# A change to a kernel

A Trainium2 kernel in Tile. Each change is traced through the code before it is run; then its result is given, and at the end why.

## The inputs

From the reference program:

~~~python
D_MODEL = 1024
BATCH = 1
SEQ = 1024
DEPTH = 2
N_MIXERS = 2
N_MLA_LAYERS = (DEPTH + 1) // 2
N_DIFF_LAYERS = DEPTH // 2
MLA_NOPE = 128
MLA_ROPE = 64
MLA_V = 128
MLA_HEADS = D_MODEL // MLA_V
MLA_Q_LORA = 384
MLA_KV_LORA = 256
MLA_ROPE_THETA = 10000.0
DIFF_HEAD_DIM = 64
DIFF_HEADS = D_MODEL // (2 * DIFF_HEAD_DIM)
DIFF_ROT_DIM = DIFF_HEAD_DIM // 4
ROPE_THETA = 500000.0
D_FF = 4 * D_MODEL
Q_BLOCK = 128
DEEPNORM_ALPHA = (2 * DEPTH) ** 0.25
DEEPNORM_BETA = (8 * DEPTH) ** -0.25
LN_EPS = 1e-5
RMS_EPS = 1e-6
kernel_name = "hybrid_mla_diffattn_deepnorm"
_drawn_inputs = setup_inputs
def setup_inputs(seed: int = 0) -> dict:
    key = jax.random.key(seed)
    ks = jax.random.split(key, 24)
    f32 = jnp.float32
    nrm = lambda k, shape, scale: jax.random.normal(k, shape, f32) * scale
    na, nd, L = N_MLA_LAYERS, N_DIFF_LAYERS, DEPTH
    x = jax.random.normal(ks[0], (BATCH, SEQ, D_MODEL), f32)
    offsets = jax.random.randint(ks[1], (BATCH, 1), 0, 4096, dtype=jnp.int32)
    positions = (jnp.arange(SEQ, dtype=jnp.int32)[None, :] + offsets).astype(jnp.int32)
    return {
        "x": x,
        "positions": positions,
        "ln_mix_g": 1.0 + nrm(ks[2], (L, D_MODEL), 0.02),
        "ln_mix_b": nrm(ks[3], (L, D_MODEL), 0.02),
        "mla_w_dq": nrm(ks[4], (na, D_MODEL, MLA_Q_LORA), D_MODEL ** -0.5),
        "mla_q_norm": 1.0 + nrm(ks[5], (na, MLA_Q_LORA), 0.02),
        "mla_w_uq": nrm(ks[6], (na, MLA_Q_LORA, MLA_HEADS * (MLA_NOPE + MLA_ROPE)), MLA_Q_LORA ** -0.5),
        "mla_w_dkv": nrm(ks[7], (na, D_MODEL, MLA_KV_LORA + MLA_ROPE), D_MODEL ** -0.5),
        "mla_kv_norm": 1.0 + nrm(ks[8], (na, MLA_KV_LORA), 0.02),
        "mla_w_ukv": nrm(ks[9], (na, MLA_KV_LORA, MLA_HEADS * (MLA_NOPE + MLA_V)), MLA_KV_LORA ** -0.5),
        "mla_w_o": nrm(ks[10], (na, MLA_HEADS * MLA_V, D_MODEL), DEEPNORM_BETA * (MLA_HEADS * MLA_V) ** -0.5),
        "diff_w_qkv": nrm(ks[11], (nd, D_MODEL, 3 * DIFF_HEADS * 2 * DIFF_HEAD_DIM), D_MODEL ** -0.5),
        "diff_lambda_q1": nrm(ks[12], (nd, DIFF_HEAD_DIM), 0.1),
        "diff_lambda_k1": nrm(ks[13], (nd, DIFF_HEAD_DIM), 0.1),
        "diff_lambda_q2": nrm(ks[14], (nd, DIFF_HEAD_DIM), 0.1),
        "diff_lambda_k2": nrm(ks[15], (nd, DIFF_HEAD_DIM), 0.1),
        "diff_subln": 1.0 + nrm(ks[16], (nd, 2 * DIFF_HEAD_DIM), 0.02),
        "diff_w_o": nrm(ks[17], (nd, DIFF_HEADS * 2 * DIFF_HEAD_DIM, D_MODEL), DEEPNORM_BETA * D_MODEL ** -0.5),
        "ln_ffn_g": 1.0 + nrm(ks[18], (L, D_MODEL), 0.02),
        "ln_ffn_b": nrm(ks[19], (L, D_MODEL), 0.02),
        "ffn_w_up": nrm(ks[20], (L, D_MODEL, D_FF), D_MODEL ** -0.5),
        "ffn_w_down": nrm(ks[21], (L, D_FF, D_MODEL), DEEPNORM_BETA * D_FF ** -0.5),
    }
def setup_inputs(seed=0):
    import zlib
    import numpy as np
    out = dict(_drawn_inputs(seed))
    spreads = {}
    factors = {'mla_q_norm': 8.0,
     'mla_kv_norm': 8.0,
     'diff_lambda_q1': 3.893,
     'diff_lambda_q2': 8.0,
     'diff_lambda_k2': 3.407,
     'diff_subln': 65.557}
    for name, (base, spread) in spreads.items():
        noise = np.random.default_rng([zlib.crc32(name.encode()), seed]).standard_normal(out[name].shape)
        drawn = base * np.exp(spread * noise) if base else spread * noise
        out[name] = __import__('jax').numpy.asarray(drawn.astype(out[name].dtype))
    for name, factor in factors.items():
        out[name] = (out[name] * factor).astype(out[name].dtype)
    return out
~~~

## The kernel

This version passes the check below.

~~~python
import math
from contextlib import ExitStack
import numpy as np
import concourse.bass as bass
import concourse.tile as tile
from concourse import mybir
from concourse.masks import make_identity
from concourse._compat import with_exitstack
F32 = mybir.dt.float32
F32R = mybir.dt.float32r
BF16 = mybir.dt.bfloat16
F16 = mybir.dt.float16
I32 = mybir.dt.int32
AF = mybir.ActivationFunctionType
ALU = mybir.AluOpType
AX = mybir.AxisListType
DRAM = bass.MemoryType.DRAM
PSUM = bass.MemoryType.PSUM
P = 128
S = 1024
D = 1024
NT = S // P
KT = D // P
H = 8
DFF = 4096
NF = DFF // P
QL = 384
KVL = 256
RP = 64
MLA_SCALE = (128 + 64) ** -0.5
DIFF_SCALE = 64 ** -0.5
ALPHA = 4 ** 0.25
LAMBDA_INIT = 0.8 - 0.6 * math.exp(-0.3)
LN_EPS = 1e-5
RMS_EPS = 1e-6
NEG = -1e30
MAGIC = 12582912.0
P_SCALE = 2.0 ** 15
MLA_LEAD = 0.35
MLA_LAG = 1
LAST_UNITS = [0, 1, 2, 3]
OUT_TILES = list(range(8))
DIFF_LEAD = 0.5
DIFF_LAG = 1
TWO_PI_PARTS = []
_rest = 2 * math.pi
for _ in range(3):
    _e = math.floor(math.log2(_rest)) - 7
    _c = math.floor(_rest / 2.0 ** _e) * 2.0 ** _e
    TWO_PI_PARTS.append(_c)
    _rest -= _c
TWO_PI_PARTS.append(float(np.float32(_rest)))
PI_IN = 3.1415925
def inv_freq_table():
    cols = []
    for d, theta in ((64, 10000.0), (16, 500000.0)):
        e = -(np.arange(0, d, 2, dtype=np.float32) / np.float32(d))
        cols.append((np.float64(theta) ** e.astype(np.float64)).astype(np.float32))
    return np.concatenate(cols)[None, :]
@with_exitstack
def trunk(ctx: ExitStack, tc: tile.TileContext, a: dict, inv_freq: bass.AP, out: bass.AP):
    nc = tc.nc
    ctx.enter_context(nc.allow_non_contiguous_dma(reason="weight column blocks"))
    def pool(name, bufs=1, **kw):
        return tc.tile_pool(name=name, bufs=bufs, **kw)
    def phase_pool(stack, name, bufs=1, side="left"):
        return stack.enter_context(pool(name, bufs, side=side, reuse_waits="tile"))
    cp = ctx.enter_context(pool("const"))
    xtp = ctx.enter_context(pool("xt", 8))
    wp = ctx.enter_context(pool("w"))
    sm = ctx.enter_context(pool("small", 4))
    dram = ctx.enter_context(pool("dram", 1, space=DRAM))
    ps = ctx.enter_context(pool("ps", 2, space=PSUM))
    def ps_wide(name):
        return ps.tile([P, 1024], F32, tag="s", name=name)
    def ps_tp(name):
        return ps.tile([P, 512], F32, tag="tp", name=name)
    def ps_mm(name):
        return ps.tile([P, 512], F32, tag="mm", name=name)
    def f(t):
        return t.bitcast(F32)
    ident = cp.tile([P, P], F32, name="ident")
    make_identity(nc, ident)
    ident_r = cp.tile([P, P], F32R, name="ident_r")
    nc.vector.tensor_copy(out=ident_r, in_=ident)
    ident_b = cp.tile([P, P], BF16, name="ident_b")
    nc.vector.tensor_copy(out=ident_b, in_=ident)
    mask_b = cp.tile([P, P], BF16, name="mask_b")
    nc.gpsimd.memset(mask_b, 0.0)
    nc.gpsimd.affine_select(
        out=mask_b, in_=mask_b, pattern=[[-1, P]], compare_op=ALU.is_ge, fill=NEG, base=0, channel_multiplier=1
    )
    def consts(name, values):
        t = cp.tile([P, len(values)], F32, name=name)
        for n, v in enumerate(values):
            nc.vector.memset(t[:, n : n + 1], v)
        return t
    eps_t = consts("eps_t", [LN_EPS, RMS_EPS])
    def bcast(src, n, name, p_, tag):
        t = p_.tile([P, n], F32, name=name, tag=tag)
        nc.gpsimd.dma_start(out=t, in_=src.to_broadcast([P, n]))
        return t
    def split(hi, lo, src):
        nc.scalar.copy(out=hi, in_=src)
        nc.vector.tensor_tensor(out=lo, in0=src, in1=f(hi), op=ALU.subtract)
    def rstd_of(ssq, inv_n, eps, name):
        y = sm.tile([P, 1], F32, tag="rs_y", name=f"y_{name}")
        r = sm.tile([P, 1], F32, tag="rs_r", name=f"r_{name}")
        t = sm.tile([P, 1], F32, tag="rs_t", name=f"t_{name}")
        nc.vector.tensor_scalar(out=y, in0=ssq, scalar1=inv_n, scalar2=eps, op0=ALU.mult, op1=ALU.add)
        nc.scalar.activation(t, y, AF.Ln)
        nc.scalar.activation(r, t, AF.Exp, scale=-0.5)
        nc.vector.scalar_tensor_tensor(out=t, in0=r, scalar=y, in1=r, op0=ALU.mult, op1=ALU.mult)
        nc.vector.tensor_scalar(out=t, in0=t, scalar1=-0.5, scalar2=1.5, op0=ALU.mult, op1=ALU.add)
        nc.vector.tensor_tensor(out=r, in0=r, in1=t, op=ALU.mult)
        return r
    def load_split(src, dims, name, hi=None, lo=None, p_=None, tag="ws", bufs=6):
        raw = wp.tile([P] + dims, F32, tag="raw", name=f"{name}_raw", bufs=3)
        if isinstance(src, list):
            for n, part in enumerate(src):
                nc.sync.dma_start(out=raw[:, n], in_=part)
        else:
            nc.sync.dma_start(out=raw, in_=src)
        if hi is None:
            hi = p_.tile([P] + dims, F32R, tag=tag, name=f"{name}_hi", bufs=bufs)
            lo = p_.tile([P] + dims, F32R, tag=tag, name=f"{name}_lo", bufs=bufs)
        split(hi, lo, raw)
        return hi, lo
    def mm3(dst, terms, first=True, last=True):
        n = len(terms)
        for m, (l, r) in enumerate(terms):
            nc.tensor.matmul(dst, l, r, start=first and m == 0, stop=last and m == n - 1)
    def p3(lh, ll, rh, rl):
        return [(lh, rh), (lh, rl), (ll, rh)]
    def new_xt(c, nm):
        return [
            [xtp.tile([P, 4, 512], F32R, tag="xt", name=f"xt_{nm}{c}{hf}{w}") for w in "hl"] for hf in range(2)
        ]
    def transpose_in(src, xt_c, ii, nm):
        for hf in range(2):
            pt = ps_tp(f"tp_{nm}{hf}").rearrange("p (k q) -> p k q", k=4)
            for k in range(4):
                kk = hf * 4 + k
                nc.tensor.transpose(out=pt[:, k, :], in_=src[:, kk * P : (kk + 1) * P], identity=ident)
            hi, lo = xt_c[hf]
            split(hi[:, :, ii * P : (ii + 1) * P], lo[:, :, ii * P : (ii + 1) * P], pt)
    def xs(xt, kk, i0, n):
        c = i0 // 512
        hi, lo = xt[c][kk // 4]
        o = i0 % 512
        return hi[:, kk % 4, o : o + n], lo[:, kk % 4, o : o + n]
    def residual(xrow, y, scale, nm):
        n = sm.tile([P, 1], F32, tag="rsum", name=f"rsum_{nm}")
        nc.vector.scalar_tensor_tensor(
            out=xrow, in0=xrow, scalar=scale, in1=y, op0=ALU.mult, op1=ALU.add, accum_out=n
        )
        nc.vector.tensor_scalar(out=n, in0=n, scalar1=-1.0 / D, scalar2=None, op0=ALU.mult)
        return n
    def ln_stats(xrow, nmean, junk, nm):
        ssq = sm.tile([P, 1], F32, tag="lnsq", name=f"lnsq_{nm}")
        nc.scalar.activation(junk, xrow, AF.Square, bias=nmean, accum_out=ssq)
        return rstd_of(ssq, 1.0 / D, LN_EPS, f"ln_{nm}")
    def ln_apply(dst, xrow, nmean, r, g, b, done=None):
        w = D // 2 if done else D
        for c0 in range(0, D, w):
            c = slice(c0, c0 + w)
            nc.vector.scalar_tensor_tensor(
                out=dst[:, c], in0=xrow[:, c], scalar=nmean, in1=g[:, c], op0=ALU.add, op1=ALU.mult
            )
            nc.vector.scalar_tensor_tensor(
                out=dst[:, c], in0=dst[:, c], scalar=r, in1=b[:, c], op0=ALU.mult, op1=ALU.add
            )
            if done:
                done(c)
    def out_proj(layer, w_o, x_src, nm, stack):
        wo, st = {}, {}
        order = [3, 4, 5, 6, 7, 0, 1, 2]
        def weights(k):
            src = w_o[k * P : (k + 1) * P, :]
            if 3 <= k < 7:
                t = xtp.tile([P, 2, D], F32R, tag="xt", name=f"wo{nm}{k}")
                wo[k] = load_split(src, [D], f"wo{nm}{k}", hi=t[:, 0, :], lo=t[:, 1, :])
            else:
                if not st:
                    st["op"] = phase_pool(stack, f"op{nm}", side="right")
                wo[k] = load_split(src, [D], f"wo{nm}{k}", p_=st["op"], tag="wo", bufs=8)
        def tile_steps(i, x_t, p_=None, bufs=4):
            t = {}
            def start():
                ot = wp.tile([P, H, P], F32, tag="raw", name=f"ot{nm}{i}", bufs=3)
                nc.sync.dma_start(out=ot, in_=ot_d[layer, :, :, i * P : (i + 1) * P].rearrange("h p q -> p h q"))
                t["x"] = x_t()
                nc.sync.dma_start(out=t["x"], in_=x_src[i * P : (i + 1) * P, :])
                for hf in range(2):
                    hl = [
                        (p_ or st["op"]).tile([P, 4, P], F32R, tag="ot", name=f"ot{w}{nm}{i}{hf}", bufs=bufs)
                        for w in "hl"
                    ]
                    split(*hl, ot[:, hf * 4 : hf * 4 + 4, :])
                    t[hf] = hl
            def products(k):
                if k == order[0]:
                    t["y"] = ps_wide(f"o{nm}{i}")
                lh, ll = (w[:, k % 4, :] for w in t[k // 4])
                for nh in range(2):
                    ns = slice(nh * 512, (nh + 1) * 512)
                    mm3(t["y"][:, ns], p3(lh, ll, wo[k][0][:, ns], wo[k][1][:, ns]), first=k == order[0], last=k == order[-1])
            def end():
                nmean = residual(t["x"], t["y"], ALPHA, f"m{nm}{i}")
                st[i] = t["x"], nmean, ln_stats(t["x"], nmean, t["y"], f"m{nm}{i}")
            return [(0.1, start)] + [(1.3, lambda k=k: products(k)) for k in order] + [(0.1, end)]
        return weights, tile_steps, st
    ot_d = dram.tile([2, H, P, S], F32, name="ot_d")
    x1_d = dram.tile([S, D], F32, name="x1_d")
    NFR = 40
    trig_s = cp.tile([P, NT, NFR], F32, name="trig_s")
    trig_c = cp.tile([P, NT, NFR], F32, name="trig_c")
    pos_i = cp.tile([P, NT], I32, name="pos_i")
    nc.gpsimd.dma_start(out=pos_i, in_=a["positions"].rearrange("o (i p) -> p (o i)", p=P))
    pos_f = cp.tile([P, NT], F32, name="pos_f")
    frq = bcast(inv_freq, NFR, "frq", cp, "frq")
    def make_trig():
        tmp = wp.tile([P, 3, NT, NFR], F32, tag="raw", name="trig_tmp", bufs=3)
        ang, n, r = tmp[:, 0], tmp[:, 1], tmp[:, 2]
        nc.vector.tensor_copy(out=pos_f, in_=pos_i)
        nc.vector.tensor_tensor(
            out=ang,
            in0=pos_f.unsqueeze(2).to_broadcast([P, NT, NFR]),
            in1=frq.unsqueeze(1).to_broadcast([P, NT, NFR]),
            op=ALU.mult,
        )
        for shift, dst in ((0.0, trig_s), (0.25, trig_c)):
            nc.vector.tensor_scalar(
                out=n, in0=ang, scalar1=1.0 / (2 * math.pi), scalar2=shift, op0=ALU.mult, op1=ALU.add
            )
            nc.vector.tensor_scalar(out=n, in0=n, scalar1=MAGIC, scalar2=None, op0=ALU.add)
            nc.vector.tensor_scalar(out=n, in0=n, scalar1=-MAGIC, scalar2=None, op0=ALU.add)
            src = ang
            for c in TWO_PI_PARTS:
                nc.vector.scalar_tensor_tensor(out=r, in0=n, scalar=-c, in1=src, op0=ALU.mult, op1=ALU.add)
                src = r
            if shift:
                nc.vector.tensor_scalar(out=r, in0=r, scalar1=math.pi / 2, scalar2=None, op0=ALU.add)
            nc.vector.tensor_scalar(out=r, in0=r, scalar1=PI_IN, scalar2=-PI_IN, op0=ALU.min, op1=ALU.max)
            sin_ins = nc.scalar.activation(dst, r, AF.Sin)
        with tc.issue_after(sin_ins.ins):
            nc.scalar.preload_act_table_set("natural_log_exp_and_others")
    def softmax_exp(sps, nk, p_, nm, bufs):
        nmx = sm.tile([P, 1], F32, tag="nmx", name=f"nmx_{nm}")
        nc.vector.tensor_reduce(out=nmx, in_=sps[:, :nk], axis=AX.X, op=ALU.max, negate=True)
        pe = p_.tile([P, 1024], F32, tag="p", name=f"p_{nm}", bufs=bufs) if p_ else sps
        sume = sm.tile([P, 1], F32, tag="sume", name=f"sume_{nm}")
        nc.scalar.activation(pe[:, :nk], sps[:, :nk], AF.Exp, bias=nmx, accum_out=sume)
        rec = sm.tile([P, 1], F32, tag="rec", name=f"rec_{nm}")
        nc.vector.reciprocal(rec, sume)
        return pe, sume, rec
    def scores(sps, i, pairs):
        nk = (i + 1) * P
        for c0 in range(0, nk, 512):
            n = max(256, min(512, nk - c0))
            dst = sps[:, c0 : c0 + n]
            diag = c0 <= i * P < c0 + 512
            for m, (q_, k_) in enumerate(pairs):
                nc.tensor.matmul(dst, q_, k_(c0 // 512, n), start=m == 0, stop=m == len(pairs) - 1)
                if m == 0 and diag:
                    nc.tensor.matmul(sps[:, i * P : (i + 1) * P], ident_b, mask_b, start=False, stop=False)
    def weights_out(pe, scale, i, pts, key, p_, nm, tag, bufs):
        nk = (i + 1) * P
        nj = i + 1 + (i + 1) % 2
        ph = p_.tile([P, 2 * S], F16, tag=tag, name=f"ph{nm}", bufs=bufs)
        if i % 2 == 0:
            pts[key] = p_.tile([P, 2, 2 * nj, P], F16, tag=f"pt16{i}", name=f"pt16{nm}")
            nc.gpsimd.memset(ph[:, : 2 * nj * P].rearrange("q (w n) -> q w n", w=2)[:, :, nk : nk + P], 0.0)
        hi, lo = ph[:, :nk], ph[:, nj * P : nj * P + nk]
        nc.scalar.mul(hi, pe[:, :nk], scale)
        nc.vector.scalar_tensor_tensor(
            out=lo, in0=pe[:, :nk], scalar=scale, in1=hi, op0=ALU.mult, op1=ALU.subtract
        )
        nc.sync.dma_start(
            out=pts[key][:, i % 2],
            in_=ph[:, : 2 * nj * P].rearrange("q (a k) -> q a k", k=P),
            transpose=True,
        )
    def pv_steps(u, tile_of, v_of, p_, nm, bufs, finish):
        st = {}
        nj = 2 * u + 2
        def widened(jj):
            if jj == 0:
                st["p"] = tile_of().rearrange("k t (w j) q -> k w j t q", w=2)
            hi = p_.tile([P, 2, 2, P], F32R, tag="pt", name=f"pth_{nm}_{jj}", bufs=bufs)
            lo = p_.tile([P, 2, 2, P], F32R, tag="pt", name=f"ptl_{nm}_{jj}", bufs=bufs)
            nc.scalar.copy(out=hi, in_=st["p"][:, 0, 2 * jj : 2 * jj + 2])
            nc.scalar.copy(out=lo, in_=st["p"][:, 1, 2 * jj : 2 * jj + 2])
            st[jj] = [t.rearrange("k j t q -> k j (t q)") for t in (hi, lo)]
        def product(jj):
            if jj == 0:
                st["av"] = ps_mm(f"av_{nm}")[:, :256]
            hi, lo = st.pop(jj)
            for j2 in range(2):
                j = 2 * jj + j2
                vh, vl = v_of(j)
                mm3(st["av"], p3(vh, vl, hi[:, j2, :], lo[:, j2, :]), first=j == 0, last=j == nj - 1)
            if jj == u:
                finish(st["av"])
        steps = [(0.0, lambda: widened(0))]
        for jj in range(u + 1):
            if jj < u:
                steps.append((0.0, lambda jj=jj: widened(jj + 1)))
            steps.append((1.3, lambda jj=jj: product(jj)))
        return steps
    def merge(main, fill, lead=1.0):
        tm = sum(c for c, _ in main) or 1.0
        tf = sum(c for c, _ in fill) or 1.0
        dm = df = 0.0
        out_, m, n = [], 0, 0
        while m < len(main) or n < len(fill):
            if n < len(fill) and (m == len(main) or df / tf * lead <= dm / tm):
                df += fill[n][0]
                out_.append(fill[n])
                n += 1
            else:
                dm += main[m][0]
                out_.append(main[m])
                m += 1
        return out_
    def attention(score_steps, value_steps, filler, s_lead, lag=0):
        def unit(n):
            h, u = divmod(n, 4)
            return h, LAST_UNITS[u] if h == H - 1 else u
        def unit_scores(n):
            h, u = unit(n)
            return score_steps(h, 2 * u) + score_steps(h, 2 * u + 1) if h < H else []
        for n in range(-1, 4 * H + lag):
            values = value_steps(*unit(n - lag)) if n >= lag else []
            fill = filler(*divmod(n, 4)) if n < 4 * H else filler(H - 1, n - 4 * H + 4)
            for _, step in merge(merge(values, unit_scores(n + 1), s_lead), fill):
                step()
    op_stack = ExitStack()
    with ExitStack() as ml:
        ws = phase_pool(ml, "mla_ws")
        kp = phase_pool(ml, "mla_k")
        kA = kp.tile([P, S], F32R, name="kA")
        kB = kp.tile([P, S], F32R, name="kB")
        cT_stack = ExitStack()
        mp = phase_pool(cT_stack, "mla", side="right")
        cT = [mp.tile([P, 5, S], F32R, name=f"cT_{w}") for w in "hl"]
        with ExitStack() as mas:
            ma = phase_pool(mas, "mla_a")
            xt = [new_xt(c, "a") for c in range(2)]
            def load_x(i):
                xn = wp.tile([P, D], F32, tag="raw", name=f"xin_{i}", bufs=3)
                nc.sync.dma_start(out=xn, in_=a["x"][0, i * P : (i + 1) * P, :])
                transpose_in(xn, xt[i // 4], i % 4, f"xin{i}")
            load_x(0)
            make_trig()
            wdq, wdkv = [], []
            for nm, wt, wd in (("mla_w_dq", wdq, QL), ("mla_w_dkv", wdkv, KVL + RP)):
                for k in range(0, KT, 2):
                    src = a[nm][0, k * P : (k + 2) * P, :].rearrange("(k p) n -> p k n", p=P)
                    in_ws = nm == "mla_w_dq" and k < 4
                    hl = load_split(
                        src,
                        [2, wd],
                        f"{nm}{k}",
                        p_=ws if in_ws else ma,
                        tag="ws" if in_ws else nm,
                        bufs=4 if nm == "mla_w_dq" else 8,
                    )
                    wt.append(hl)
                load_x(1 if nm == "mla_w_dq" else 2)
            g_bc = ma.tile([P, QL + KVL], F32, name="g_bc")
            nc.gpsimd.dma_start(out=g_bc[:, :QL], in_=a["mla_q_norm"].to_broadcast([P, QL]))
            nc.gpsimd.dma_start(out=g_bc[:, QL:], in_=a["mla_kv_norm"].to_broadcast([P, KVL]))
            nc.vector.tensor_scalar(
                out=g_bc[:, :QL], in0=g_bc[:, :QL], scalar1=MLA_SCALE, scalar2=None, op0=ALU.mult
            )
            def down_proj(i):
                if i + 3 < NT:
                    load_x(i + 3)
                cn = ma.tile([P, 640], F32, tag="cn", name=f"cn_{i}", bufs=2)
                pkv = None
                for nm, wt, wd, o, nn in (("q", wdq, QL, 0, QL), ("kv", wdkv, KVL + RP, QL, KVL)):
                    pd = ps_mm(f"d{nm}_{i}")[:, :wd]
                    for k in range(KT):
                        xh, xl = xs(xt, k, i * P, P)
                        wh, wl = (t[:, k % 2, :] for t in wt[k // 2])
                        mm3(pd, p3(xh, xl, wh, wl), first=k == 0, last=k == KT - 1)
                    ssq = sm.tile([P, 1], F32, tag="ssq", name=f"ssq{nm}_{i}")
                    nc.scalar.activation(cn[:, o : o + nn], pd[:, :nn], AF.Square, accum_out=ssq)
                    r = rstd_of(ssq, 1.0 / nn, RMS_EPS, f"{nm}{i}")
                    nc.vector.scalar_tensor_tensor(
                        out=cn[:, o : o + nn],
                        in0=pd[:, :nn],
                        scalar=r,
                        in1=g_bc[:, o : o + nn],
                        op0=ALU.mult,
                        op1=ALU.mult,
                    )
                    pkv = pd
                kr = ma.tile([P, RP], F32, tag="kr", name=f"kr_{i}", bufs=2)
                tmp = ma.tile([P, 4, 32], F32, tag="ktmp", name=f"ktmp_{i}", bufs=2)
                x1, x2 = pkv[:, KVL : KVL + 32], pkv[:, KVL + 32 : KVL + 64]
                cs, sn = trig_c[:, i, :32], trig_s[:, i, :32]
                nc.vector.tensor_tensor(out=tmp[:, 0, :], in0=x1, in1=cs, op=ALU.mult)
                nc.vector.tensor_tensor(out=tmp[:, 1, :], in0=x2, in1=sn, op=ALU.mult)
                nc.vector.tensor_tensor(out=tmp[:, 2, :], in0=x2, in1=cs, op=ALU.mult)
                nc.vector.tensor_tensor(out=tmp[:, 3, :], in0=x1, in1=sn, op=ALU.mult)
                nc.gpsimd.tensor_tensor(out=kr[:, :32], in0=tmp[:, 0, :], in1=tmp[:, 1, :], op=ALU.subtract)
                nc.gpsimd.tensor_tensor(out=kr[:, 32:], in0=tmp[:, 2, :], in1=tmp[:, 3, :], op=ALU.add)
                z = ma.tile([P, 3, RP], F32R, tag="kz", name=f"kz_{i}", bufs=2)
                nc.scalar.copy(out=z[:, 0, :], in_=kr)
                nc.vector.tensor_tensor(out=z[:, 1, :], in0=kr, in1=f(z[:, 0, :]), op=ALU.subtract)
                nc.scalar.copy(out=z[:, 2, :], in_=f(z[:, 0, :]))
                return cn, z
            def down_transposed(i, cn, z):
                pt = ps_tp(f"kt{i}")
                for k, dst in ((0, kA), (1, kB)):
                    nc.tensor.transpose(
                        out=pt[:, k * P : (k + 1) * P].bitcast(F32R),
                        in_=z[:, k : k + 2, :].rearrange("p a r -> p (a r)"),
                        identity=ident_r,
                    )
                    nc.scalar.copy(out=dst[:, i * P : (i + 1) * P], in_=pt[:, k * P : (k + 1) * P])
                for k0, nb in ((0, 3), (3, 2)):
                    pt = ps_tp(f"ct{i}_{k0}").rearrange("p (k q) -> p k q", k=4)
                    for k in range(nb):
                        nc.tensor.transpose(
                            out=pt[:, k, :], in_=cn[:, (k0 + k) * P : (k0 + k + 1) * P], identity=ident
                        )
                    sl = (slice(None), slice(k0, k0 + nb), slice(i * P, (i + 1) * P))
                    split(cT[0][sl], cT[1][sl], pt[:, :nb, :])
            prev = None
            for i in range(NT):
                cur = down_proj(i)
                if prev:
                    down_transposed(i - 1, *prev)
                prev = cur
            down_transposed(NT - 1, *prev)
        ah = phase_pool(ml, "mla_h")
        wuq = a["mla_w_uq"][0].rearrange("(k p) (h r) -> p k h r", p=P, h=H)
        wukv = a["mla_w_ukv"][0].rearrange("(k p) n -> p k n", p=P)
        P_BUFS, PT_BUFS = 3, 4
        qr = {}
        vv = {}
        qn, kn = {}, {}
        wq, wk = {}, {}
        pts = {}
        def rope_steps(half):
            st = {}
            def start():
                st["w"] = load_split(
                    [wuq[:, k, 4 * half : 4 * half + 4, 128:192] for k in range(3)], [3, 4, RP], f"wuqr{half}", p_=ws, bufs=4
                )
                for g in (2 * half, 2 * half + 1):
                    qr[g] = xtp.tile([P, 2, S], F32R, tag="xt", name=f"qr_{g}")
            def tile_(i):
                pq = ps_mm(f"qr{half}_{i}")[:, :256]
                tk = slice(i * P, (i + 1) * P)
                for k in range(3):
                    wh, wl = (t[:, k].rearrange("p h r -> p (h r)") for t in st["w"])
                    mm3(pq, p3(cT[0][:, k, tk], cT[1][:, k, tk], wh, wl), first=k == 0, last=k == 2)
                pq = pq.rearrange("p (h r) -> p h r", h=4)
                x1, x2 = pq[:, :, :32], pq[:, :, 32:]
                cs = trig_c[:, i, :32].unsqueeze(1).to_broadcast([P, 4, 32])
                sn = trig_s[:, i, :32].unsqueeze(1).to_broadcast([P, 4, 32])
                tmp = ah.tile([P, 4, 4, 32], F32, tag="pt", name=f"qtmp{half}_{i}", bufs=PT_BUFS)
                nc.vector.tensor_tensor(out=tmp[:, 0], in0=x1, in1=cs, op=ALU.mult)
                nc.vector.tensor_tensor(out=tmp[:, 1], in0=x2, in1=sn, op=ALU.mult)
                nc.vector.tensor_tensor(out=tmp[:, 2], in0=x2, in1=cs, op=ALU.mult)
                nc.vector.tensor_tensor(out=tmp[:, 3], in0=x1, in1=sn, op=ALU.mult)
                nc.gpsimd.tensor_tensor(out=tmp[:, 0], in0=tmp[:, 0], in1=tmp[:, 1], op=ALU.subtract)
                nc.gpsimd.tensor_tensor(out=tmp[:, 2], in0=tmp[:, 2], in1=tmp[:, 3], op=ALU.add)
                z = ah.tile([P, 4, 2, 2, 32], F32R, tag="pt", name=f"qz{half}_{i}", bufs=PT_BUFS)
                for part, src in ((0, tmp[:, 0]), (1, tmp[:, 2])):
                    nc.scalar.copy(out=z[:, :, 0, part, :], in_=src)
                    nc.vector.tensor_tensor(
                        out=z[:, :, 1, part, :], in0=src, in1=f(z[:, :, 0, part, :]), op=ALU.subtract
                    )
                zf = z.rearrange("p h w a r -> p h (w a r)")
                pt = ps_tp(f"qt{half}_{i}").rearrange("p (k q) -> p k q", k=4)
                for k in range(4):
                    nc.tensor.transpose(out=pt[:, k, :].bitcast(F32R), in_=zf[:, k, :], identity=ident_r)
                nc.vector.tensor_copy(out=qr[2 * half][:, :, tk], in_=pt[:, 0:2, :])
                nc.scalar.copy(out=qr[2 * half + 1][:, :, tk], in_=pt[:, 2:4, :])
            return [(0.1, start)] + [(1.0, lambda i=i: tile_(i)) for i in range(NT)]
        def proj_steps(h):
            g, hh = divmod(h, 2)
            def load():
                wq[g] = load_split([wuq[:, k, 2 * g : 2 * g + 2, :128] for k in range(3)], [3, 2, P], f"wuq{g}", p_=ws, bufs=4)
                wk[g] = load_split(wukv[:, :, g * 512 : (g + 1) * 512], [2, 512], f"wukv{g}", p_=ws, tag="wukv", bufs=2)
                for h2 in (2 * g, 2 * g + 1):
                    vv[h2] = xtp.tile([P, 2, NT, P], F32R, tag="xt", name=f"v{h2}")
            def value(i):
                vwh, vwl = (t.rearrange("p k (h r) -> p k h r", h=2)[:, :, :, 128:] for t in wk[g])
                pv = ps_mm(f"v{g}_{i}").rearrange("p (j h n) -> p j h n", j=2, h=2)
                for j in range(2):
                    tk = slice((i + j) * P, (i + j + 1) * P)
                    for k in range(2):
                        mm3(
                            pv[:, j],
                            p3(cT[0][:, 3 + k, tk], cT[1][:, 3 + k, tk], vwh[:, k], vwl[:, k]),
                            first=k == 0,
                            last=k == 1,
                        )
                for h2 in range(2):
                    t = vv[2 * g + h2]
                    split(t[:, 0, i : i + 2, :], t[:, 1, i : i + 2, :], pv[:, :, h2, :])
            def alloc():
                qn[h] = xtp.tile([P, 2, S], F32R, tag="xt", name=f"qn{h}")
                kn[h] = {}
            def chunk(c, dst_h, dst_l, w, off, nk, nm):
                ck = slice(c * 512, (c + 1) * 512)
                pq = ps_mm(f"{nm}{h}_{c}")
                for k in range(nk):
                    mm3(
                        pq,
                        p3(w[0](k), w[1](k), cT[0][:, off + k, ck], cT[1][:, off + k, ck]),
                        first=k == 0,
                        last=k == nk - 1,
                    )
                split(dst_h, dst_l, pq)
            def keys(c):
                t_ = ah.tile([P, 2, 512], F32R, tag="kn", name=f"kn{h}_{c}", bufs=3)
                kn[h][c] = t_
                chunk(c, t_[:, 0], t_[:, 1], [lambda k, t=t: t[:, k, hh * 256 : hh * 256 + P] for t in wk[g]], 3, 2, "kn")
            def queries(c):
                ck = slice(c * 512, (c + 1) * 512)
                chunk(c, qn[h][:, 0, ck], qn[h][:, 1, ck], [lambda k, t=t: t[:, k, hh, :] for t in wq[g]], 0, 3, "qn")
            return load, alloc, keys, queries, value
        def mla_score(h, i):
            return [(1.1 * (i // 4 + 1), lambda: mla_score_tile(h, i))]
        def mla_score_tile(h, i):
            g, hh = divmod(h, 2)
            q_ = slice(i * P, (i + 1) * P)
            nk = (i + 1) * P
            sps = ps_tp(f"s{h}_{i}") if i < 4 and h not in (0, 2) else ps_wide(f"s{h}_{i}")
            qh, ql = qn[h][:, 0, q_], qn[h][:, 1, q_]
            kh, kl = (lambda c, n, w=w: kn[h][c][:, w, :n] for w in range(2))
            ka, kb = (lambda c, n, t=t: t[:, c * 512 : c * 512 + n] for t in (kA, kB))
            qrh = qr[g][:, hh, q_]
            scores(sps, i, [(qh, kh), (qh, kl), (ql, kh), (qrh, ka), (qrh, kb)])
            pe, _, rec = softmax_exp(sps, nk, None, f"{h}_{i}", 0)
            nc.vector.tensor_scalar(out=rec, in0=rec, scalar1=P_SCALE, scalar2=None, op0=ALU.mult)
            weights_out(pe, rec, i, pts, (h, i // 2), ah, f"{h}_{i}", "p", P_BUFS)
        def mla_value(h, u):
            def finish(av):
                ob = sm.tile([P, 256], F32, tag="ob", name=f"ob{h}_{u}", bufs=2)
                nc.scalar.mul(ob, av, 1.0 / P_SCALE)
                nc.sync.dma_start(out=ot_d[0, h, :, u * 256 : (u + 1) * 256], in_=ob)
            return pv_steps(
                u,
                lambda: pts.pop((h, u)),
                lambda j: (vv[h][:, 0, j, :], vv[h][:, 1, j, :]),
                ah,
                f"{h}_{u}",
                PT_BUFS,
                finish,
            )
        proj, done = {}, set()
        def mla_filler(h, u):
            if (h, u) in done:
                return []
            done.add((h, u))
            if h == H - 1:
                return last_filler(u)
            if u == 3:
                h += 1
                _, _, keys, queries, value = proj[h]
                steps = [(1.3, lambda: keys(1)), (2.0, lambda: queries(1))]
                return steps + ([(1.3, lambda i=i: value(i)) for i in (0, 2)] if h % 2 == 0 else [])
            if u == 0:
                return [(1.3, lambda i=i: proj[h][4](i)) for i in (4, 6)] if h % 2 == 0 else []
            if u == 1:
                return rope_steps(1) if h == 2 else []
            proj[h + 1] = load, alloc, keys, queries, value = proj_steps(h + 1)
            steps = [(0.1, load)] if h % 2 else []
            return steps + [(0.0, alloc), (1.3, lambda: keys(0)), (2.0, lambda: queries(0))]
        wo_load, o_steps, o_state = out_proj(0, a["mla_w_o"][0], a["x"][0], "A", op_stack)
        early = {}
        def last_filler(u):
            if u < 3:
                steps = [(0.1, cT_stack.close)] if u == 0 else []
                return steps + [(0.1, lambda k=k: wo_load(k)) for k in ((7, 0, 1), (2, 3, 4), (5, 6))[u]]
            def x_t(i):
                if i == 0:
                    early["x"] = xtp.tile([P, 2, D], F32, tag="xt", name="x_early")
                return early["x"][:, i]
            return o_steps(OUT_TILES[u - 3], lambda: x_t(u - 3)) if u - 3 < 2 else []
        first = mla_filler(-1, 2) + mla_filler(-1, 3) + mla_filler(0, 0)
        for _, step in merge(rope_steps(0), first):
            step()
        attention(mla_score, mla_value, mla_filler, MLA_LEAD, MLA_LAG)
    def mixer_out_and_ffn(layer, o_steps, st, n_early, op_stack, ffn_dst, nm):
        with ExitStack() as fs:
            ws = phase_pool(fs, f"ws{nm}")
            fp = phase_pool(fs, f"ffn{nm}")
            X = [fp.tile([P, D], F32, name=f"X{nm}{i}") for i in range(NT)]
            gb = {}
            xt = [None, None]
            def to_xt(dst, i, w):
                if dst[i // 4] is None:
                    dst[i // 4] = new_xt(i // 4, f"{w}{nm}")
                transpose_in(X[i], dst[i // 4], i % 4, f"{w}{nm}{i}")
            with ExitStack() as os_:
                for key in ("g", "b"):
                    gb["m" + key] = bcast(a[f"ln_mix_{key}"][layer : layer + 1, :], D, f"lnm{key}{nm}", fp, key)
                op3 = phase_pool(os_, f"ot{nm}")
                for n, i in enumerate(OUT_TILES):
                    if n >= n_early:
                        for _, step in o_steps(i, lambda i=i: X[i], op3, 6):
                            step()
                    xrow, nmean, r = st[i]
                    ln_apply(X[i], xrow, nmean, r, gb["mg"], gb["mb"])
                    if n >= n_early:
                        for j in OUT_TILES[0 if n == n_early else n - 1 : n]:
                            to_xt(xt, j, "f")
                to_xt(xt, OUT_TILES[-1], "f")
            op_stack.close()
            hp = phase_pool(fs, f"h{nm}", side="right")
            for key in ("g", "b"):
                gb["f" + key] = bcast(a[f"ln_ffn_{key}"][layer : layer + 1, :], D, f"lnf{key}{nm}", fp, key)
            wu = a["ffn_w_up"][layer].rearrange("(k p) n -> p k n", p=P)
            xt_n = [None, None]
            sizes = [2] + [3] * 10 if layer == 0 else [2, 2] + [3] * 8 + [4]
            groups = [list(range(sum(sizes[:n]), sum(sizes[: n + 1]))) for n in range(len(sizes))]
            for fg in groups:
                last = fg[-1] == NF - 1
                hs, wd = [], []
                for n, fb in enumerate(fg):
                    uh, ul = load_split(wu[:, :, fb * P : (fb + 1) * P], [KT, P], f"wu{nm}{fb}", p_=ws)
                    p_, tag = (ws, "ws") if n == 3 else (hp, "wd")
                    wd.append(
                        load_split(a["ffn_w_down"][layer, fb * P : (fb + 1) * P, :], [D], f"wd{nm}{fb}", tag=tag, p_=p_)
                    )
                    ph = ps_wide(f"h{nm}{fb}")
                    for c in range(2):
                        for k in range(KT):
                            xh, xl = xs(xt, k, c * 512, 512)
                            mm3(
                                ph[:, c * 512 : (c + 1) * 512],
                                p3(uh[:, k, :], ul[:, k, :], xh, xl),
                                first=k == 0,
                                last=k == KT - 1,
                            )
                    hr = hp.tile([P, S], F32, tag="hr", name=f"hr{nm}{fb}", bufs=1)
                    nc.scalar.activation(hr, ph, AF.Relu)
                    nc.vector.tensor_tensor(out=hr, in0=hr, in1=hr, op=ALU.mult)
                    p_, tag, nb = (wp, "raw", 3) if n == 3 else (hp, "h", 6)
                    hh = p_.tile([P, S], F32R, tag=tag, name=f"hh{nm}{fb}", bufs=nb)
                    hl = p_.tile([P, S], F32R, tag=tag, name=f"hl{nm}{fb}", bufs=nb)
                    split(hh, hl, hr)
                    hs.append((hh, hl))
                for i in range(NT):
                    tk = slice(i * P, (i + 1) * P)
                    if last:
                        wide = ps_wide(f"y{nm}{fg[0]}{i}")
                        py = [wide[:, :512], wide[:, 512:]]
                    else:
                        py = [ps_tp(f"y{nm}{fg[0]}{i}0"), ps_mm(f"y{nm}{fg[0]}{i}1")]
                    for nh in range(2):
                        ns = slice(nh * 512, (nh + 1) * 512)
                        for m in range(len(fg)):
                            mm3(
                                py[nh],
                                p3(hs[m][0][:, tk], hs[m][1][:, tk], wd[m][0][:, ns], wd[m][1][:, ns]),
                                first=m == 0,
                                last=m == len(fg) - 1,
                            )
                        if last:
                            continue
                        if fg[0] == 0:
                            nc.vector.scalar_tensor_tensor(
                                out=X[i][:, ns], in0=X[i][:, ns], scalar=ALPHA, in1=py[nh], op0=ALU.mult, op1=ALU.add
                            )
                        else:
                            nc.vector.tensor_tensor(out=X[i][:, ns], in0=X[i][:, ns], in1=py[nh], op=ALU.add)
                    if not last:
                        continue
                    def store(c=slice(0, D), i=i, tk=tk):
                        nc.sync.dma_start(out=ffn_dst[tk, c], in_=X[i][:, c])
                    nmean = residual(X[i], wide, 1.0, f"f{nm}{i}")
                    end = layer == 1 and i == NT - 1
                    r = ln_stats(X[i], nmean, wide, f"f{nm}{i}")
                    ln_apply(X[i], X[i], nmean, r, gb["fg"], gb["fb"], store if end else None)
                    if not end:
                        store()
                    if layer == 0 and i > 0:
                        to_xt(xt_n, i - 1, "n")
            if layer == 0:
                to_xt(xt_n, NT - 1, "n")
            return xt_n
    xt1 = mixer_out_and_ffn(0, o_steps, o_state, 2, op_stack, x1_d, "A")
    op_stack = ExitStack()
    wo_load, o_steps, o_state = out_proj(1, a["diff_w_o"][0], x1_d, "B", op_stack)
    with ExitStack() as df:
        pp = phase_pool(df, "diff_p")
        dp_stack = ExitStack()
        dp = phase_pool(dp_stack, "diff", side="right")
        D_P_BUFS, D_PT_BUFS = 2, 6
        ones_r = pp.tile([P, P], F32R, name="ones_r")
        nc.vector.memset(f(ones_r), 1.0)
        lamv = wp.tile([P, 4, 64], F32, tag="raw", name="lamv", bufs=3)
        for n, key in enumerate(("q1", "k1", "q2", "k2")):
            nc.gpsimd.dma_start(out=lamv[:, n, :], in_=a[f"diff_lambda_{key}"].to_broadcast([P, 64]))
        ldot = cp.tile([P, 2], F32, name="ldot")
        for n in range(2):
            nc.vector.tensor_tensor(
                out=lamv[:, 2 * n, :], in0=lamv[:, 2 * n, :], in1=lamv[:, 2 * n + 1, :], op=ALU.mult
            )
            nc.vector.tensor_reduce(out=ldot[:, n : n + 1], in_=lamv[:, 2 * n, :], axis=AX.X, op=ALU.add)
        nc.scalar.activation(ldot, ldot, AF.Exp)
        nlam = cp.tile([P, 1], F32, name="nlam")
        nc.vector.tensor_tensor(out=nlam, in0=ldot[:, 1:2], in1=ldot[:, 0:1], op=ALU.subtract)
        nc.vector.tensor_scalar(out=nlam, in0=nlam, scalar1=-LAMBDA_INIT, scalar2=None, op0=ALU.add)
        span = cp.tile([P, 1], F32, name="span")
        nc.vector.tensor_scalar(out=span, in0=nlam, scalar1=-1.0, scalar2=None, op0=ALU.mult)
        nc.vector.tensor_tensor(out=span, in0=span, in1=nlam, op=ALU.max)
        nc.vector.tensor_scalar(
            out=span, in0=span, scalar1=1.0 / P_SCALE, scalar2=1.0 / P_SCALE, op0=ALU.mult, op1=ALU.add
        )
        unit = cp.tile([P, 1], F32, name="unit")
        nc.vector.reciprocal(unit, span)
        gsub = cp.tile([P, 1], F32, name="gsub")
        nc.sync.dma_start(out=gsub, in_=a["diff_subln"].rearrange("o p -> p o"))
        nc.vector.tensor_scalar(out=gsub, in0=gsub, scalar1=1.0 - LAMBDA_INIT, scalar2=None, op0=ALU.mult)
        wqkv = a["diff_w_qkv"][0].rearrange("(k p) (t h n) -> p k t h n", p=P, t=3, h=H)
        w3, qT, kT, dv, dpts, dz, qkv_ps, pe1 = {}, {}, {}, {}, {}, {}, {}, {}
        def qkv_load(h):
            w3[h] = []
            for k in range(0, KT, 2):
                hl = load_split(
                    [wqkv[:, k + kk, :, h, :] for kk in range(2)], [2, 3, P], f"wqkv{h}{k}", p_=dp, bufs=8
                )
                w3[h].append([t.rearrange("p k t n -> p k (t n)") for t in hl])
        def qkv_alloc(h):
            if h == 0:
                q_tile(0, 0)
                work_tiles(0, 0)
            dv[h] = pp.tile([P, 2, NT, P], F32R, tag="v", name=f"dv{h}", bufs=2)
        def q_tile(h, i):
            qT[h, i] = dp.tile([P, 4, P], F32R, tag="qT", name=f"qT{h}_{i}", bufs=8)
        def work_tiles(h, i):
            dz[h, i] = (
                dp.tile([P, 4, 3, 64], F32R, tag="dz", name=f"dz{h}_{i}", bufs=2),
                dp.tile([P, 4, 64], F32, tag="qk", name=f"qk{h}_{i}", bufs=1),
                dp.tile([P, 4, 4, 8], F32, tag="rtmp", name=f"rtmp{h}_{i}", bufs=1),
            )
        def qkv_part(h, i, k0):
            if k0 == 0:
                qkv_ps[h, i] = ps_mm(f"qkv{h}_{i}")[:, :384]
            pq = qkv_ps[h, i]
            for k in (k0, k0 + 1):
                xh, xl = xs(xt1, k, i * P, P)
                wh, wl = (t[:, k % 2, :] for t in w3[h][k // 2])
                mm3(pq, p3(xh, xl, wh, wl), first=k == 0, last=k == KT - 1)
            if k0 + 2 == KT:
                qkv_out(h, i, qkv_ps.pop((h, i)))
        def qkv_out(h, i, pq):
            if (h, i) != (0, 0):
                work_tiles(h, i)
            z, qk, tmp = dz[h, i]
            nc.scalar.mul(qk[:, :2, :], pq[:, :128].rearrange("p (m r) -> p m r", m=2), DIFF_SCALE)
            nc.scalar.copy(out=qk[:, 2:, :], in_=pq[:, 128:256].rearrange("p (m r) -> p m r", m=2))
            split(dv[h][:, 0, i, :], dv[h][:, 1, i, :], pq[:, 256:384])
            cs = trig_c[:, i, 32:40].unsqueeze(1).to_broadcast([P, 4, 8])
            sn = trig_s[:, i, 32:40].unsqueeze(1).to_broadcast([P, 4, 8])
            x1, x2 = qk[:, :, 0:8], qk[:, :, 8:16]
            nc.vector.tensor_tensor(out=tmp[:, 0], in0=x1, in1=cs, op=ALU.mult)
            nc.vector.tensor_tensor(out=tmp[:, 1], in0=x2, in1=sn, op=ALU.mult)
            nc.vector.tensor_tensor(out=tmp[:, 2], in0=x2, in1=cs, op=ALU.mult)
            nc.vector.tensor_tensor(out=tmp[:, 3], in0=x1, in1=sn, op=ALU.mult)
            nc.vector.tensor_tensor(out=x1, in0=tmp[:, 0], in1=tmp[:, 1], op=ALU.subtract)
            nc.vector.tensor_tensor(out=x2, in0=tmp[:, 2], in1=tmp[:, 3], op=ALU.add)
            nc.scalar.copy(out=z[:, :, 0, :], in_=qk)
            nc.vector.tensor_tensor(out=z[:, :, 1, :], in0=qk, in1=f(z[:, :, 0, :]), op=ALU.subtract)
            nc.scalar.copy(out=z[:, 0:2, 2, :], in_=f(z[:, 0:2, 0, :]))
        def qk_transposed(h, i):
            z = dz.pop((h, i))[0]
            if (h, i) != (0, 0):
                q_tile(h, i)
            pt = ps_tp(f"dq{h}_{i}").rearrange("p (k q) -> p k q", k=4)
            for m in range(2):
                for w in range(2):
                    nc.tensor.transpose(
                        out=pt[:, 2 * m + w, :].bitcast(F32R),
                        in_=z[:, m, w : w + 2, :].rearrange("p w r -> p (w r)"),
                        identity=ident_r,
                    )
            nc.scalar.copy(out=qT[h, i], in_=pt)
            pt = ps_tp(f"dk{h}_{i}").rearrange("p (k q) -> p k q", k=4)
            for m in range(2):
                nc.tensor.transpose(
                    out=pt[:, m, :].bitcast(F32R),
                    in_=z[:, 2 + m, 0:2, :].rearrange("p w r -> p (w r)"),
                    identity=ident_r,
                )
            if i % 4 == 0:
                kT[h, i // 4] = pp.tile([P, 2, 512], F32R, tag="kT", name=f"kT{h}_{i}", bufs=3)
            nc.vector.tensor_copy(out=kT[h, i // 4][:, :, i % 4 * P : (i % 4 + 1) * P], in_=pt[:, 0:2, :])
        def qkv_steps(h, i):
            steps = []
            if i == 0:
                steps.append((0.0, lambda: (qkv_load(h), qkv_alloc(h))))
            for k0 in range(0, KT, 2):
                steps.append((1.0, lambda k0=k0: qkv_part(h, i, k0)))
                if k0 == 4 and i > 0:
                    steps.append((0.1, lambda: qk_transposed(h, i - 1)))
            if i == NT - 1:
                steps.append((0.1, lambda: qk_transposed(h, i)))
            return steps
        def diff_score(h, i):
            return [(0.5 * (i // 4 + 1), lambda m=m: diff_score_map(h, i, m)) for m in range(2)]
        def diff_score_map(h, i, m):
            nk = (i + 1) * P
            if m == 0:
                pe1[h, i] = qT.pop((h, i))
                q = pe1[h, i]
            else:
                q = pe1[h, i][0]
            sps = ps_wide(f"ds{h}_{i}_{m}")
            scores(sps, i, [(q[:, 2 * m + w, :], lambda c, n: kT[h, c][:, m, :n]) for w in range(2)])
            nj = i + 1 + (i + 1) % 2
            if m == 0:
                pe1[h, i] = q, *softmax_exp(sps, nk, pp, f"d{h}_{i}_0", D_P_BUFS)
                return
            _, p1, s1, r1 = pe1.pop((h, i))
            p2, _, r2 = softmax_exp(sps, nk, None, f"d{h}_{i}_1", 0)
            nc.vector.tensor_scalar(out=r2, in0=r2, scalar1=s1, scalar2=nlam, op0=ALU.mult, op1=ALU.mult)
            nc.vector.scalar_tensor_tensor(
                out=p1[:, :nk], in0=p2[:, :nk], scalar=r2, in1=p1[:, :nk], op0=ALU.mult, op1=ALU.add
            )
            nc.vector.tensor_tensor(out=r1, in0=r1, in1=unit, op=ALU.mult)
            weights_out(p1, r1, i, dpts, (h, i // 2), pp, f"d{h}_{i}", "ph", 2)
        def diff_value(h, u):
            st = {}
            def finish(av):
                ob = sm.tile([P, 256], F32, tag="ob", name=f"dob{h}_{u}", bufs=2)
                nc.scalar.mul(ob, av, span)
                sq = pp.tile([P, 256], F32, tag="pt", name=f"sq{h}_{u}", bufs=D_PT_BUFS)
                nc.vector.tensor_tensor(out=sq, in0=ob, in1=ob, op=ALU.mult)
                sqs = pp.tile([P, 2, 256], F32R, tag="pt", name=f"sqs{h}_{u}", bufs=D_PT_BUFS)
                split(sqs[:, 0, :], sqs[:, 1, :], sq)
                st["o"] = ob, sq, sqs
            def normed():
                ob, sq, sqs = st["o"]
                pm = ps_mm(f"ms{h}_{u}")[:, :256]
                for w in range(2):
                    nc.tensor.matmul(pm, ones_r, sqs[:, w, :], start=w == 0, stop=w == 1)
                nc.scalar.activation(sq, pm, AF.Ln, scale=1.0 / P, bias=eps_t[:, 1:2])
                nc.scalar.activation(sq, sq, AF.Exp, scale=-0.5)
                nc.vector.scalar_tensor_tensor(out=ob, in0=ob, scalar=gsub, in1=sq, op0=ALU.mult, op1=ALU.mult)
                nc.sync.dma_start(out=ot_d[1, h, :, u * 256 : (u + 1) * 256], in_=ob)
            steps = pv_steps(
                u,
                lambda: dpts.pop((h, u)),
                lambda j: (dv[h][:, 0, j, :], dv[h][:, 1, j, :]),
                pp,
                f"d{h}_{u}",
                D_PT_BUFS,
                finish,
            )
            late = norm_late.pop() if norm_late else None
            norm_late.append((0.5, normed))
            return steps[:2] + ([late] if late else []) + steps[2:]
        def diff_filler(h, u):
            if h == H - 1 and u >= 2:
                return last_filler(u)
            if h == H - 1:
                return [s for t in ((6, 7), ())[u] for s in qkv_steps(h, t)]
            tiles = ([(h, 6)], [(h, 7), (h + 1, 0)], [(h + 1, 1), (h + 1, 2), (h + 1, 3)], [(h + 1, 4), (h + 1, 5)])[u]
            steps = [s for t in tiles if t[0] < H for s in qkv_steps(*t)]
            return steps
        early = {}
        def last_filler(u):
            if u == 2:
                return [(0.1, lambda k=k: wo_load(k)) for k in range(3, 7)]
            def x_t(i):
                if i == 0:
                    early["x"] = xtp.tile([P, 2, D], F32, tag="xt", name="x_earlyB")
                return early["x"][:, i]
            steps = [(0.1, dp_stack.close)] + [(0.1, lambda k=k: wo_load(k)) for k in (7, 0, 1, 2)] if u == 3 else []
            return steps + (o_steps(OUT_TILES[u - 3], lambda: x_t(u - 3)) if u < 5 else [])
        for t in range(4):
            for _, step in qkv_steps(0, t):
                step()
        norm_late = []
        attention(diff_score, diff_value, diff_filler, DIFF_LEAD, DIFF_LAG)
        norm_late.pop()[1]()
    mixer_out_and_ffn(1, o_steps, o_state, 2, op_stack, out[0], "B")
_INS = [
    "x", "positions", "ln_mix_g", "ln_mix_b", "mla_w_dq", "mla_q_norm", "mla_w_uq", "mla_w_dkv", "mla_kv_norm",
    "mla_w_ukv", "mla_w_o", "diff_w_qkv", "diff_lambda_q1", "diff_lambda_k1", "diff_lambda_q2", "diff_lambda_k2",
    "diff_subln", "diff_w_o", "ln_ffn_g", "ln_ffn_b", "ffn_w_up", "ffn_w_down",
]
def kernel(**inputs):
    import concourse.bacc as bacc
    from concourse.bass_utils import run_bass_kernel_spmd
    nc = bacc.Bacc("TRN2", target_bir_lowering=False, num_devices=1)
    arrays, aps = {}, {}
    host = {name: np.ascontiguousarray(inputs[name]) for name in _INS}
    host["inv_freq"] = inv_freq_table()
    for name, arr in host.items():
        arrays[f"in_{name}_dram"] = arr
        aps[name] = nc.dram_tensor(
            f"in_{name}_dram", arr.shape, mybir.dt.from_np(arr.dtype), kind="ExternalInput"
        ).ap()
    out = nc.dram_tensor("out_0_dram", (1, S, D), F32, kind="ExternalOutput").ap()
    inv_freq = aps.pop("inv_freq")
    with tile.TileContext(nc) as tc:
        trunk(tc, aps, inv_freq, out)
    r = run_bass_kernel_spmd(nc, [arrays], core_ids=[0])
    return r.results[0]["out_0_dram"]
~~~

## The check

Each version is built for the chip and then run in the instruction-level simulator with its race detector on. The run must end, and the outputs must be finite and agree with the reference within bounds. A version can fail by a data race, a semaphore race, a deadlock, NaN or inf, wrong values, a read of memory that it has not written, or a refusal by the build. The simulator fills memory that was never written with NaN and refuses most reads of bytes that still belong to an earlier tile. Tile gives a tile its slot at its first write; tiles of one tag take their slots in the order in which the code first writes them, while other ready work may be reordered; a deadlock over slots is found when the kernel is built.

## Change 1, to the kernel above

~~~diff
--- before.py
+++ after.py
@@ -37,9 +37,9 @@
 MAGIC = 12582912.0
 P_SCALE = 2.0 ** 15
 MLA_LEAD = 0.35
-MLA_LAG = 1
-LAST_UNITS = [0, 1, 2, 3]
-OUT_TILES = list(range(8))
+MLA_LAG = 2
+LAST_UNITS = [1, 2, 3, 0]
+OUT_TILES = [2, 3, 0, 1, 4, 5, 6, 7]
 DIFF_LEAD = 0.5
 DIFF_LAG = 1
 TWO_PI_PARTS = []
~~~

### Trace

1. The diff, hunk by hunk.
   - `MLA_LAG` goes 1 to 2. MLA values trail scores by three units, touching the `pt16*` tags, `xt` slots and the tail fillers.
   - `LAST_UNITS` becomes [1, 2, 3, 0]. It sets the unit order of head 7 inside `attention`, which MLA and diff both use.
   - `OUT_TILES` becomes [2, 3, 0, 1, 4, 5, 6, 7]. It sets the out-projection order for both layers.

2. MLA head 7, values against out-projection. With lag 2 the loop runs n = -1..33. Values run `unit(n - 2)`: n=30 gives (7,1), n=31 (7,2), n=32 (7,3), n=33 (7,0). `last_filler(3)` at n=31 builds tile 2 and `last_filler(4)` at n=32 builds tile 3. Both read `ot_d` columns 256..511, written by `finish` of (7,1) at n=30. n=33 calls filler(7,5), and `u - 3 < 2` yields []. Tiles 0 and 1 are read in `mixer_out_and_ffn`, after n=33. The order is consistent.

3. Do the MLA scores find their operands? At n=27 tiles 2 and 3 need `kn[7][0]` and queries chunk 0, filled by `mla_filler(6, 2)` at n=26. At n=28 tiles 4 and 5 need chunk 1, filled by `keys(1)` and `queries(1)` at n=27. Those lookups succeed.

4. The `pt16{i}` slots have one buffer per tag. In ordinary heads, scores of unit n+1 and values of n-2 are three units apart, below the period of four. In head 7, scores of (7,1) at n=27 meet values of (6,1), also at n=27, so the first tile's request precedes `widened(0)` in code. Whether this stalls depends on scheduler behaviour not printed. It remains a possible deadlock over slots, found only after tracing ends.

5. Diff head 7 uses the same `LAST_UNITS`, while `diff_filler` still produces tiles in order. n=26 gives tiles 1,2,3; n=27 gives 4,5; n=28 gives 6; n=29 gives 7. `qk_transposed(h, i - 1)`, which sets `qT[h, i-1]` through `q_tile`, sits after k0 == 4 of tile i. Does every score pop `qT.pop((h, i))` after that?

6. n=27: scores are now tiles 2 and 3, four steps of 0.5. Values are (6,2): 3 × 1.3 plus 0.5 for `normed`, 4.4 in all. With lead 0.5 the main order starts s2m0, w0, w1, late, p0, s2m1, s3m0. s3m0 comes at dm = 2.8 of 6.4, a ratio of 0.4375. Fill totals 8.2, and `qk_transposed(7, 3)` is emitted at df = 3.0, ratio 0.366. The merge test `df / tf * lead <= dm / tm` emits it first, so tile 3 is found, narrowly.

7. n=28: scores are unit (7,2), tiles 4 and 5, each map costing 0.5 × 2 = 1.0, 4.0 in all. Values are (6,3): 4 × 1.3 + 0.5 = 5.7. Inner merge:
   - s4m0 goes first at 0 <= 0; then score progress times lead is 0.125.
   - w0, w1, late bring dm to 0.5/5.7 = 0.088, so p0 follows, giving 1.8/5.7 = 0.316.
   - s4m1 passes (0.125), then s5m0 passes (0.25).

   `qT[7,4]` exists from tile 5's steps at n=27. s5m0 comes at outer dm = 1 + 0.5 + 1.3 + 1 = 3.8 of 9.7, ratio 0.392.

8. Fill at n=28 is `qkv_steps(7, 6)`, total 4.1: three parts of 1.0, then `qk_transposed(7, 5)` at df = 3.0, ratio 0.73. By ratio 0.392 only k0=0 and k0=2 are out (df = 2.0, 0.488). s5m0 therefore calls `qT.pop((7, 5))` before any `q_tile(7, 5)`. `qT` is a plain dict and `pop` has no default, so Python raises KeyError while the kernel is built.

9. n=29 has the same fault: s6m0 runs after only one part of tile 7, before `qk_transposed(7, 6)`. In the old order, tiles 4 and 5 were scored at n=29 and 6 and 7 at n=30, each after its filler.

10. The diff out-projection taken alone: values (7,1) run at n=29, and tiles 2 and 3 are read at n=31 and n=32. `normed` for (7,1) is inserted one unit later, at n=30. This ordering holds.

11. Ranking: the missing `qT[7,5]` is certain, independent of schedule, and met during tracing, before the slot question of step 4 can be decided or anything simulated. The forecast is that the build stops on a KeyError in `diff_score_map`.

Verdict before the run: the build refuses it (chance of passing: 2 in 100).

### Result

The version read memory that it had not written, or went out of bounds.

~~~text
RuntimeError: Attempt to read data for sbuf tensor kT7_4_16066 (id: 2269) accessed memory that's potentially conflicting with
  - kT6_0_14847 (line 798, id: 2068)
~~~

## Trying a fix

The message says that a read of `kT7_4` touched bytes still held by `kT6_0` (line 798). Tag `kT` has three buffers, so `kT7_4` follows `kT6_0` in its slot. `LAST_UNITS = [1, 2, 3, 0]` scores tiles 4 and 5 at n=28. Tile 4 has nk = 640, but `n = max(256, ...)` reads 256 columns of `kT7_4`. Only `qk_transposed(7, 4)` has run; columns 128 to 255 come from `qk_transposed(7, 5)`, inside tile 6's filler at n=28. This read precedes step 8's missing `qT[7,5]`, which has the same root. Tiles 6 and 7 repeat the slip at n=29. Head 7's projections must run one unit sooner: tile 6 at n=27 and tile 7 at n=28. Mending `diff_filler` keeps the new order; restoring `LAST_UNITS` would also disturb `OUT_TILES`.

~~~diff
--- before.py
+++ after.py
@@ -867,6 +867,8 @@
                 return last_filler(u)
             if h == H - 1:
-                return [s for t in ((6, 7), ())[u] for s in qkv_steps(h, t)]
+                return [s for t in ((7,), ())[u] for s in qkv_steps(h, t)]
             tiles = ([(h, 6)], [(h, 7), (h + 1, 0)], [(h + 1, 1), (h + 1, 2), (h + 1, 3)], [(h + 1, 4), (h + 1, 5)])[u]
+            if h == H - 2 and u == 3:
+                tiles = tiles + [(h + 1, 6)]
             steps = [s for t in tiles if t[0] < H for s in qkv_steps(*t)]
             return steps
~~~

`qk_transposed(7, 5)` now ends within n=27, and those of tiles 6 and 7 within n=28, each before its scores. At n=27 tile 3's transpose comes at 3.0 of 12.3 fill, ahead of its score at 0.4375. Eight `qT` buffers hold head 7's eight tiles. The MLA `pt16` request ahead of its last reader remains a risk, though the `xt` tag already shows that pattern in the passing kernel. Chance of passing: 80 in 100.

The patched version passed the check.

The run confirms that completing tile 5's transpose before tile 4's scores cures the fault for the check; the patched version was not run on a chip. The cause errs on "step 8's missing `qT[7,5]`": it is present. "Tiles 6 and 7 repeat the slip at n=29" is false: `((6, 7), ())[u]` finishes both at n=28. So in the patch only tile 6 moves one unit sooner; tile 7 was already projected at n=28 and stays there. Tile 6's fill beside n=28's scores is given up; the two edits of the patch were not tested apart, and no other printed place needs mending.

## Why change 1 failed

The deciding rule is the checker's: it refuses most reads of bytes that still belong to an earlier tile, this matmul's among them. It falls on a read that the code itself widens: tile 4 needs 128 columns of the second key tile for its result, but the floor of 256 in `scores` makes its matmuls read tile 5's columns too. Before the change, `LAST_UNITS = [0, 1, 2, 3]` scored tiles 4 and 5 at n=29, after the whole n=28 filler, which protected that read.

By the code a chip's values would not suffer: the stale columns feed only PSUM columns 640..767, while `softmax_exp` and `weights_out` read `:nk`. Chip: not run.

On a chip. Only the checker objects to this; by the code and the pages no harm to the result on a chip follows (not run).

The trace in hindsight. Step 5 misread the filler. It said "n=28 gives 6; n=29 gives 7", but `((6, 7), ())[u]` gives both tiles at u=0 and none at u=1. Step 8 therefore used a total of 4.1; it is 4.1 + 4.2 = 8.3. Recounted, s4m1 is followed by `qk_transposed(7, 5)` (3.0/8.3 = 0.361 against 3.8/9.7 = 0.392) and the k0=6 part, then s5m0. `qT[7, 5]` exists, so there is no KeyError. Step 9 is false for the same reason: tiles 6 and 7 are complete after n=28. Step 11's "certain" falls with them, and so does the verdict that the build refuses it: the message is the simulator's, raised at a read.

Steps 5 to 8 tested only the `qT` lookup. No step computed the key width in `scores`.

Step 4's slot suspicion did not come true: the patched version keeps `MLA_LAG = 2` and the reordered head 7, and it passes.

To carry over. When a change scores units earlier relative to a filler that writes their keys, compute the full width each matmul reads, padding included, and check that every column is written before it. Index the filler's nested tuples by hand before summing merge costs.
